# A change to a kernel

A Trainium2 kernel in raw Bass. Each change is traced through the code before it is run; then its result is given, and at the end why.

## The inputs

From the reference program:

~~~python
D_MODEL = 1024
BATCH = 1
SEQ = 256
DEPTH = 1
DEC_BATCH = 8
DEC_SEQ = 8
PAST_LEN = 2048
PAGE_SIZE = 128
D_CONF = D_MODEL
CONF_KERNEL = 31
D_SSM = D_MODEL
SSM_HEAD_DIM = 64
SSM_HEADS = D_SSM // SSM_HEAD_DIM
SSM_GROUPS = 2
SSM_HPG = SSM_HEADS // SSM_GROUPS
SSM_STATE = 128
SSM_CONV = 4
SSD_CHUNK = 128
XBC_DIM = D_SSM + 2 * SSM_GROUPS * SSM_STATE
D_MIX = D_CONF + D_SSM
IN_COLS = 2 * D_CONF + D_SSM + XBC_DIM + SSM_HEADS
MOE_GROUPS = 4
EXPERTS_PER_GROUP = 8
N_EXPERTS = MOE_GROUPS * EXPERTS_PER_GROUP
TOP_K_INNER = 2
D_EXPERT = D_MODEL // 2
EPS = 1e-6
kernel_name = 'hymba_conformer_ssd_hmoe_step'
~~~

The reference program's inputs, by name, type and shape:

~~~text
x_prompt: float32 [1, 256, 1024]
x_sample: float32 [8, 8, 1024]
state_conf_conv: float32 [1, 8, 30, 1024]
state_ssm_conv: float32 [1, 8, 3, 1536]
state_ssm: float32 [1, 8, 16, 64, 128]
ln_mix: float32 [1, 1024]
w_in: float32 [1, 1024, 4624]
conf_dw_w: float32 [1, 31, 1024]
conf_dw_b: float32 [1, 1024]
conf_ln_g: float32 [1, 1024]
conf_ln_b: float32 [1, 1024]
ssm_conv_w: float32 [1, 4, 1536]
ssm_conv_b: float32 [1, 1536]
ssm_dt_bias: float32 [1, 16]
ssm_a_log: float32 [1, 16]
ssm_d: float32 [1, 16]
ssm_norm_g: float32 [1, 1024]
w_out: float32 [1, 2048, 1024]
ln_ffn: float32 [1, 1024]
router_group_w: float32 [1, 1024, 4]
router_group_b: float32 [1, 4]
router_expert_w: float32 [1, 4, 1024, 8]
router_expert_b: float32 [1, 4, 8]
expert_w_gate: float32 [1, 32, 1024, 512]
expert_w_up: float32 [1, 32, 1024, 512]
expert_w_down: float32 [1, 32, 512, 1024]
ln_final: float32 [1024]
~~~

## The kernel

This version passes the check below. Parts that the changes do not touch are left out, as marked.

~~~python
from contextlib import ExitStack
import concourse.bass as bass
from concourse import mybir
ALU = mybir.AluOpType
ACT = mybir.ActivationFunctionType
AX = mybir.AxisListType
F32 = mybir.dt.float32
I32 = mybir.dt.int32
P = 128
D = 1024
KD = D // P
TP = 256
NB, TB = 8, 8
TS = NB * TB
T = TP + TS
TILES = [(0, 128), (128, 128), (256, 64)]
NC = D // P
KW = 31
HIST = KW - 1
SW = 4
SH = SW - 1
H, HD, NS, G = 16, 64, 128, 2
XBC = D + 2 * G * NS
XC_N = XBC // P
C_UA, C_UB, C_Z, C_X, C_DT = 0, D, 2 * D, 3 * D, 3 * D + XBC
SEQ_W = HIST + TB
U_W = HIST + TP + NB * SEQ_W
XSEQ_W = SH + TB
X_W = SH + TP + NB * XSEQ_W
EPS = 1e-6
NE, EG, NG = 32, 8, 4
FE = 512
CAP = 64
MAXPASS = T // CAP
NC_POOL = 6
BIG = 8192.0
R = 6
UNIT = 4096
UNITS = ["ub0", "ua0", "ub1", "ua1", "x0", "x1", "x2", "z0", "z1", "o0", "o1", "o2", "o3"]
N_MIX = len(UNITS)
def expert_units():
    units = []
    for i in range(NE // 2):
        units += [(m, 2 * i + j) for j in range(2) for m in range(2)]
        if i:
            units += [(2, 2 * i - 2), (2, 2 * i - 1)]
    return units + [(2, NE - 2), (2, NE - 1)]
EXPERT = expert_units()
E_AT = {unit: j for j, unit in enumerate(EXPERT)}
R_DWB, R_LNG, R_LNB, R_NG, N_PAR = KW, KW + 1, KW + 2, KW + 3, KW + 4
STATE_ORDER = [b + NB // 2 * j for b in range(NB // 2) for j in range(2)]
def bank_jobs():
    jobs = [(("xt", r, q), "dve") for r in range(3) for q in range(2)]
    for half in range(2):
        own = range(4 * half, 4 * half + 4)
        jobs += [(("in", "b", c), "act") for c in own]
        if half == 0:
            jobs += [(("par",), "act"), (("spar",), "act")]
            jobs += [(("cst", h, q), "act") for h in range(2) for q in range(2)]
        jobs += [(("in", "a", c), "act") for c in own]
    jobs += [(("in", "dt", 0), "act")]
    for c in range(XC_N):
        jobs += [(("in", "x", c), "act")]
        if c == 0:
            jobs += [(("dtT",), "act")]
        if c == 1:
            jobs += [(("ut", q), "act") for q in range(2)] + [(("us", q), "act") for q in range(2)]
    def z(c):
        return [(("in", "z", c), "act")]
    def scan_a(r):
        own = [(("xT", r, q), "dve") for q in range(2)] + [(("bc", r), "dve"), (("ac", r), "act")]
        return own + [(("seg", r, q), "act") for q in range(4)]
    jobs += z(0) + z(1)
    jobs += [(("xtail", q), "act") for q in range(3)] + [(("xs", q), "act") for q in range(3)]
    jobs += z(2) + [(("mean4",), "act")] + z(3) + [(("mean",), "dve")] + z(4)
    jobs += scan_a(0)[0:2] + z(5) + scan_a(0)[2:] + z(6) + [(("var4",), "act")] + scan_a(1) + [(("eb", q), "act") for q in range(2)]
    jobs += [(("var",), "act")] + z(7)
    jobs += [((kind, 0, q), "act") for kind in ("yd", "st") for q in range(2)]
    jobs += [(("xT2",), "dve"), (("bc2",), "dve"), (("ac2",), "act"), (("seg2",), "act")]
    jobs += [(("eb2", g), "act") for g in range(G)]
    jobs += [(("hpT", q), "act") for q in range(2)] + [(("st", 1, q), "dve") for q in range(2)]
    jobs += [(("yo", q), "dve") for q in range(2)] + [(("yd", 1, q), "dve") for q in range(2)]
    jobs += [(("yds", g), "dve") for g in range(G)]
    for b in STATE_ORDER:
        jobs += [(("h0T", b, 0), "act"), (("h0T", b, 1), "dve")]
    jobs += [(("yos",), "dve"), (("yoT",), "dve")]
    for c in range(2):
        jobs += [(("sts", c, q), "dve") for q in range(2)]
    jobs += [((name,), "act") for name in ("rms4", "rms14", "rms", "rms1")]
    for c in range(2, NC):
        jobs += [(("sts", c, q), "dve") for q in range(2)]
    jobs += [(("out", 0, q), "dve") for q in range(2)] + [(("out", 1, 0), "dve")]
    jobs += [(("h2", 0, q), "dve") for q in range(2)] + [(("out", 1, 1), "dve")]
    jobs += [(("h2", 1, q), "dve") for q in range(2)] + [(("outs",), "dve")]
    jobs += [(("lg",), "dve")] + [(("h2", 2, q), "dve") for q in range(2)]
    jobs += [(("lg2",), "dve"), (("rank",), "dve"), (("first",), "dve"), (("slots",), "dve")]
    return jobs
JOBS = bank_jobs()
J = {name: n for n, (name, _) in enumerate(JOBS)}
N_CONV = J[("ac", 0)]
OUT_JOBS = [("out", r, q) for r in range(2) for q in range(2)] + [("outs",)]
def bank_table():
    fixed = {("yos",): 2, ("mean",): 3}
    aside = {J[("mean",)]: [("mean",)], J[("h0T", 0, 0)]: [("yos",)], J[("yoT",)]: OUT_JOBS, J[("h2", 0, 0)]: [("lg",)]}
    until = {name: J[name] + 1 for name in (("yos",), ("lg",))}
    until.update({name: len(JOBS) for name in OUT_JOBS})
    until[("mean",)] = J[("seg", 0, 2)]
    banks, prev, last, held, own = [], [], {}, {}, {}
    b = -1
    for n, (name, _) in enumerate(JOBS):
        for wide in aside.get(n, []):
            k = 3 + OUT_JOBS.index(wide) if wide in OUT_JOBS else fixed.get(wide, (b + 1) % 8)
            while held.get(k, 0) > n:
                k = (k + 1) % 8
            own[wide], held[k] = k, until[wide]
            b = k
        if name in own:
            k = own[name]
        else:
            b = (b + 1) % (6 if n < N_CONV else 8)
            while held.get(b, 0) > n:
                b = (b + 1) % 8
            k = b
        banks.append(k)
        prev.append(last.get(k))
        last[k] = n
    return banks, prev
BANK, PREV = bank_table()
def moe_jobs():
    tokens = lambda i: [("tokens", (i, h), "xgt", 2 * i + h + 1) for h in range(2)]
    down = lambda i: [("down", 2 * i + j, "yo", 2 * i + j + 1) for j in range(2)]
    jobs = tokens(0)
    for i in range(NE // 2):
        jobs += [("gate", 2 * i + j, "hid", 2 * i + j + 1) for j in range(2)]
        jobs += tokens(i + 1) if i + 1 < NE // 2 else []
        jobs += down(i - 1) if i else []
        jobs += [("hidden", i, "hidt", i + 1)]
    return jobs + down(NE // 2 - 1)
MOE_JOBS = moe_jobs()
M = {(kind, at): n for n, (kind, at, _, _) in enumerate(MOE_JOBS)}
RANK = {}
for _who in ("act", "dve"):
    for _i, _n in enumerate([n for n, (_, who) in enumerate(JOBS) if who == _who]):
        RANK[_n] = _i
def build(nc, A, O):
    hn_dram = nc.dram_tensor("hn_scratch", (T, D), F32).ap()
    with ExitStack() as ctx:
        def sb(name, shape, dt=F32):
            return ctx.enter_context(nc.sbuf_tensor(name, shape, dt))
        sems = {}
        def S(name):
            if name not in sems:
                sems[name] = ctx.enter_context(nc.semaphore("s_" + name))
            return sems[name]
        bank = [ctx.enter_context(nc.psum_tensor(f"bank{i}", [P, 512], F32)) for i in range(8)]
        ring = sb("ring", [P, R, UNIT])
        xv = sb("x_v_y", [P, 3 * D + 2 * NC * T])
        xtf, vy = xv[:, 0:3 * D], xv[:, 3 * D:]
        xt = xtf.rearrange("p (r d) -> p r d", r=3)
        ra = sb("region_a", [P, NC * U_W + KD * T])
        rb = sb("region_b", [P, XC_N * X_W])
        zz = sb("zz", [P, NC, T])
        xcx = sb("xcx", [P, XC_N * (T + TS)])
        vv, yt = (vy[:, NC * T * i:NC * T * i + NC * T].rearrange("p (c t) -> p c t", c=NC) for i in range(2))
        xc = xcx[:, 0:XC_N * T].rearrange("p (c t) -> p c t", c=XC_N)
# ... lines 166 to 170 left out
        tri, later, before, ones = (masks[:, P * i:P * i + P] for i in range(4))
# ... lines 172 to 250 left out
        def moe(n):
            at[0] += n
            assert at[0] <= NC * U_W + KD * T
            return ra[:, at[0] - n:at[0]]
        r3 = lambda t: t.rearrange("p (r n) -> p r n", r=3)
        lg = r3(moe(3 * 36))
        ee = moe(2 * 3 * NE).rearrange("p (o u e) -> p o u e", o=2, u=3)
        tee = moe(2 * 3 * NE).rearrange("p (o u e) -> p o u e", o=2, u=3)
# ... lines 259 to 265 left out
        osel = zf[:, 0:2 * 3 * CAP].rearrange("p (o u s) -> p o u s", o=2, u=3)
        first = zf[:, 2048:2048 + 3 * P].rearrange("p (u s) -> p u s", u=3)
        first_off, first_at = (zf[:, 2048 + 3 * P + 6 * b:2048 + 3 * P + 6 * b + 6].rearrange("p (u j) -> p u j", u=3)
                               for b in range(2))
# ... lines 270 to 284 left out
        def job_bank(kind, at):
            return bank[M[kind, at] % 3]
        def job_free(pe, kind, at):
            n = M[kind, at]
            if n >= 3:
                pe.wait_ge(S(MOE_JOBS[n - 3][2]), MOE_JOBS[n - 3][3])
            return bank[n % 3]
        acc = bank[3:8]
        M_SSUM, M_G1, M_M1, M_M2, M_E, M_R, M_W1, M_W2, M_S1, M_S2, M_T, M_D = range(12)
        def toks(r):
            return slice(TILES[r][0], TILES[r][0] + TILES[r][1])
        def bc(ap, shape):
            return ap.to_broadcast(shape)
        def wait(eng, sem, value):
            if isinstance(value, int) and value <= 0:
                return
            eng.wait_ge(sem, value)
        def wait_apart(eng, sem, value):
            eng.wait_ge(S("ident"), 1)
            eng.wait_ge(sem, value)
        filled = S("filled")
        free = {"act": S("act_read"), "dve": S("dve_read")}
        def take(pe, *name):
            n = J[name]
            if PREV[n] is not None:
                pe.wait_ge(free[JOBS[PREV[n]][1]], RANK[PREV[n]] + 1)
            return bank[BANK[n]]
        def got(eng, *name):
            eng.wait_ge(filled, J[name] + 1)
            return bank[BANK[J[name]]]
        def read_of(name):
            n = J[name]
            return free[JOBS[n][1]], RANK[n] + 1
        def after_read(eng, *name):
            eng.wait_ge(*read_of(name))
        ring_in = [S(f"ring_in{s}") for s in range(R)]
        def landed(eng, unit):
            n = UNITS.index(unit)
            eng.wait_ge(ring_in[n % R], 16 * (n // R + 1))
            return ring[:, n % R, :]
# ... lines 325 to 329 left out
        def expert_landed(eng, m, e):
            j = E_AT[m, e]
            if j == n_slot - 2:
                eng.wait_ge(S("tenth_half"), 16)
            if j in (n_slot, n_slot + 1):
                eng.wait_ge(S("first_halves"), 32)
            eng.wait_ge(expert_in[j % n_slot], 16 * (j // n_slot + 1))
            return e_slot[j % n_slot]
# ... lines 338 to 341 left out
        def expert_src(m, e):
            w = [A["expert_w_gate"], A["expert_w_up"], A["expert_w_down"]][m % 3]
            v = w[0, e] if isinstance(e, int) else w[0, bass.ds(e, 1)].rearrange("e a b -> (e a) b")
            return v.rearrange("(p k) f -> p (k f)", p=P)
        @block.sync
        def _(sp_):
            def load_x(r, sem):
                t0, n = TILES[r]
                src = A["x_prompt"][0, t0:t0 + n, :] if r < 2 else A["x_sample"].rearrange("b t d -> (b t) d")
                sp_.dma_start(xt[0:n, r, :], src).then_inc(sem, 16)
# ... lines 352 to 354 left out
            last = {"ub0": ("in", "b", 3), "ua0": ("in", "a", 3), "ub1": ("in", "b", 7), "ua1": ("in", "a", 7),
                    "x0": ("in", "x", 3), "x1": ("in", "x", 7), "x2": ("in", "x", 11),
                    "z0": ("in", "z", 3), "z1": ("in", "z", 7)}
            col = {"ub": C_UB, "ua": C_UA, "x": C_X, "z": C_Z}
            def slot_free(n):
                if n >= R:
                    old = UNITS[n - R]
                    if old == "o3":
                        sp_.wait_ge(filled, J[("outs",)] + 1)
                    elif old[0] == "o":
                        sp_.wait_ge(S("wo_used"), int(old[1]) + 1)
                    else:
                        sp_.wait_ge(filled, J[last[old]] + 1)
            def load_unit(n):
                kind, i = UNITS[n][:-1], int(UNITS[n][-1])
                if kind == "o":
                    dst, src = ring[:, n % R, :].rearrange("p (c n) -> p c n", c=4), w_out[:, 4 * i:4 * i + 4, :]
                else:
                    c0 = col[kind] + 512 * i
                    dst, src = ring[:, n % R, :].rearrange("p (k c) -> p k c", k=KD), w_in[:, :, c0:c0 + 512]
                sp_.dma_start(dst, src).then_inc(ring_in[n % R], 16)
# ... lines 376 to 390 left out
            def load_expert(j):
                sp_.dma_start(e_slot[j % n_slot], expert_src(*EXPERT[j])).then_inc(expert_in[j % n_slot], 16)
            pair = lambda t, c: t[0, :, 2 * c:2 * c + 2].rearrange("b h p n -> (h p) b n")
            def load_states(half):
                slot_free(N_MIX + half)
                for c in range(4 * half, 4 * half + 4):
                    sp_.dma_start(h0[c], pair(A["state_ssm"], c)).then_inc(S(f"h0_in{half}"), 16)
# ... lines 398 to 405 left out
            sp_.dma_start(O["new_ssm_prompt"][0, 0].rearrange("(c h) p n -> (h p) c n", c=NC), hp)\
                .then_inc(S("hp_out"), 16)
            sp_.wait_ge(filled, J[("yos",)] + 1)
            load_unit(n_o0 + 1)
            sp_.wait_ge(S("v_norm"), 1)
# ... lines 411 to 431 left out
            for m in range(4, R):
                slot_free(N_MIX + m)
                load_expert(m + 2)
            sp_.wait_ge(filled, J[("lg2",)] + 1)
            load_expert(n_slot - 3)
            def load_half(j, h, sem):
                part = slice(UNIT // 2 * h, UNIT // 2 * h + UNIT // 2)
                sp_.dma_start(e_slot[j % n_slot][:, part], expert_src(*EXPERT[j])[:, part]).then_inc(sem, 16)
# ... lines 440 to 486 left out
            def link(ins):
                own[0] += 1
                ins.then_inc(S("pool_own"), 1)
                pool.wait_ge(S("pool_own"), own[0])
# ... lines 491 to 520 left out
            def gate(c):
                a_, s_ = uac[c % 2], sig[c % 4]
                after_read(pool, "in", "a", c)
                pool.tensor_tensor(u[:, c, HIST:HIST + TP], a_[:, 0:TP], s_[:, 0:TP], ALU.mult)
                link(pool.tensor_tensor(usc[:, c, :], a_[:, TP:T], s_[:, TP:T], ALU.mult))
                pool.tensor_copy(u_seq[:, c, :, HIST:], usc[:, c, :].rearrange("p (b t) -> p b t", b=NB))\
                    .then_inc(S("glu"), 1)
            def tap(k):
                if k == 0:
                    pool.wait_ge(*read_of(("cst", 1, 1)))
                    link(pool.tensor_tensor(acc, u_seq[:, :, :, 0:TB], w4(par, 0, NC), ALU.mult))
                    return link(pool.tensor_tensor(acc, acc, w4(par, R_DWB, NC), ALU.add))
                link(pool.tensor_tensor(tmp4, u_seq[:, :, :, k:k + TB], w4(par, k, NC), ALU.mult))
                if k < KW - 1:
                    return link(pool.tensor_tensor(acc, acc, tmp4, ALU.add))
                pool.wait_ge(filled, J[("us", 1)] + 1)
                out = vv[:, :, TP:T].rearrange("p c (b t) -> p c b t", b=NB)
                pool.tensor_tensor(out, acc, tmp4, ALU.add).then_inc(S("conv_s"), 1)
# ... lines 539 to 608 left out
            def carry_wait(w):
                pool.tensor_tensor(wait_word[:, w:w + 1], halfrow, halfrow, ALU.add)
# ... lines 611 to 638 left out
        def _(pe):
# ... lines 640 to 648 left out
            def project(name, unit, c):
                pt = take(pe, *name)
                if unit is None:
                    w, m = wdt, H
                else:
                    w, m = landed(pe, unit).rearrange("p (k c) -> p k c", k=KD)[:, :, P * c:P * c + P], P
                for k in range(KD):
                    ins = pe.matmul(pt[0:m, 0:T], w[:, k, :], ht[:, k, :], start=k == 0, stop=k == KD - 1)
                ins.then_inc(filled, 1)
# ... lines 658 to 708 left out
            def chunk_sums(name, chunks):
                pt = take(pe, name)
                for i, chunk in enumerate(chunks):
                    j = 32 * (i % 4)
                    ins = pe.matmul(pt[j:j + 32, 0:T], ones[:, 0:32], chunk, start=i < 4, stop=i >= len(chunks) - 4)
                ins.then_inc(filled, 1)
            def total(name, quarters):
                after_read(pe, name + "4")
                pe.matmul(take(pe, name)[:, 0:T], ones[:, :], quarters, start=True, stop=True).then_inc(filled, 1)
            def z_tile(c):
                project(("in", "z", c), f"z{c // 4}", c % 4)
            def scan_x(r):
                tt = toks(r)
                for q in range(2):
                    pe.wait_ge(S("xact"), q + 1)
                    pt = take(pe, "xT", r, q)
                    for k in range(4):
                        ins = pe.transpose(pt[:, P * k:P * k + P], xc[:, 4 * q + k, tt], ident[:, :])
                    ins.then_inc(filled, 1)
# ... lines 728 to 747 left out
            def scan_y(r):
                pe.wait_ge(S("mdone"), r + 1)
                for q in range(2):
                    pt = take(pe, "yd", r, q)
                    for k in range(4):
                        for hh in range(2):
                            hd = 2 * (4 * q + k) + hh
                            ins = pe.matmul(pt[64 * hh:64 * hh + 64, P * k:P * k + P],
                                            xdt[r][:, HD * hd:HD * hd + HD], seg[r][:, hd, :],
                                            start=True, stop=True)
                    ins.then_inc(filled, 1)
            def scan_states(r):
                pe.wait_ge(S("xw"), r + 1)
                for q in range(2):
                    pt = take(pe, "st", r, q)
                    for k in range(4):
                        c = 4 * q + k
                        ins = pe.matmul(pt[:, P * k:P * k + P], xw[r][:, P * c:P * c + P],
                                        bt[r][:, NS * q:NS * q + NS], start=True, stop=True)
                    ins.then_inc(filled, 1)
# ... lines 768 to 817 left out
            z_tile(3)
            total("mean", lnr)
            z_tile(4)
            scan_x(0)
# ... lines 822 to 865 left out
            pe.wait_ge(S("cm"), 1)
            yos = take(pe, "yos")
            def states_T(b):
                for q in range(2):
                    pt = take(pe, "h0T", b, q)
                    for k in range(4):
                        ins = pe.transpose(pt[:, P * k:P * k + P], h0[4 * q + k][:, b, :], ident[:, :])
                    ins.then_inc(filled, 1)
            for b in STATE_ORDER[0:2]:
                states_T(b)
            for i in range(NB // 2):
                for b in STATE_ORDER[2 * i + 2:2 * i + 4]:
                    states_T(b)
                for g in range(G):
                    for j in range(2):
                        b = STATE_ORDER[2 * i + j]
                        after_read(pe, "h0T", b, g)
                        rows, c0 = TS * g + 32 * j, TS * b + 32 * j
                        ins = pe.matmul(yos[rows:rows + 32, :], cm[:, g, c0:c0 + 32],
                                        h0t[(2 * i + j) % 4][:, 512 * g:512 * g + 512],
                                        start=i == 0, stop=i == NB // 2 - 1)
                ins.then_inc(S("yos_b") if i < NB // 2 - 1 else filled, 1)
            def sample_rows_T():
                after_read(pe, "yos")
                pt = take(pe, "yoT")
                for k in range(4):
                    ins = pe.transpose(pt[:, P * k:P * k + P], yob[:, P * k:P * k + P], ident[:, :])
                ins.then_inc(filled, 1)
            def state_update(c):
                g = c // 4
                pe.wait_ge(S("xw2"), 1)
                pe.wait_ge(S("bm"), 1)
                for q in range(2):
                    rows = slice(TS * g + 32 * q, TS * g + 32 * q + 32)
                    pt = take(pe, "sts", c, q)
                    pe.matmul(pt[:, :].rearrange("p (b n) -> p b n", b=4), xw2[rows, P * (c % 4):P * (c % 4) + P],
                              bm[rows, :, :], start=True, stop=True).then_inc(filled, 1)
            ob = [take(pe, "out", r, q) for r in range(2) for q in range(2)] + [take(pe, "outs")]
            def out_rows(c, r, q):
                w = landed(pe, f"o{c // 4}").rearrange("p (c n) -> p c n", c=4)[:, c % 4, 512 * q:512 * q + 512]
                mix = vv[:, c, toks(r)] if c < NC else yt[:, c - NC, toks(r)]
                dst = ob[2 * r + q][:, :] if r < 2 else ob[4][64 * q:64 * q + 64, :]
                return pe.matmul(dst, mix, w, start=c == 0, stop=c == 2 * NC - 1)
            for c in range(2 * NC - 4):
                if c < NC:
                    pe.wait_ge(S("v_done"), c + 1)
                if c == NC:
                    pe.wait_ge(S("y_done"), 1)
                for r in range(3):
                    for q in range(2):
                        ins = out_rows(c, r, q)
                if c % 4 == 3:
                    ins.then_inc(S("wo_used"), 1)
                if c == 0:
                    sample_rows_T()
                if 1 <= c < 3:
                    state_update(c - 1)
                if c == 2:
                    pe.wait_ge(S("ysq"), 1)
                    chunk_sums("rms4", [sq[:, k, :] for k in range(4)])
                    chunk_sums("rms14", [sq[:, 4 + k, :] for k in range(4)])
                if c == 3:
                    total("rms", rs[:, 0, :])
                    total("rms1", rs[:, 1, :])
                if 4 <= c < NC + 2:
                    state_update(c - 2)
            def last_chunks(r, halves):
                for c in range(2 * NC - 4, 2 * NC):
                    for q in halves:
                        ins = out_rows(c, r, q)
                ins.then_inc(filled, 1)
            def h2_T(r):
                n = TILES[r][1]
                pe.wait_ge(S("x2"), r + 1)
                for q in range(2):
                    pt = take(pe, "h2", r, q)
                    for k in range(4):
                        ins = pe.transpose(pt[:, P * k:P * k + n], xt[0:n, r, 4 * q + k:D:KD], ident[0:n, 0:n])
                    ins.then_inc(filled, 1)
            def logits(pt, r):
                t0, n = TILES[r]
                after_read(pe, "h2", r, 1)
                for k in range(KD):
                    ins = pe.matmul(pt[0:n, 36 * r:36 * r + 36], h2t[:, k, t0:t0 + n], wr[:, k, :],
                                    start=k == 0, stop=k == KD - 1)
                return ins
            for q in range(2):
                last_chunks(0, [q])
            last_chunks(1, [0])
            h2_T(0)
            last_chunks(1, [1])
            pe.wait_ge(S("wr_in"), 16 * 7)
            pt = take(pe, "lg")
            logits(pt, 0)
            h2_T(1)
            last_chunks(2, range(2))
            logits(pt, 1).then_inc(filled, 1)
            h2_T(2)
            logits(take(pe, "lg2"), 2).then_inc(filled, 1)
            def residual(r, halves=range(2)):
                n = TILES[r][1]
                pe.wait_ge(S("x2"), r + 1)
                for q in halves:
                    dst = acc[2 * r + q][:, :] if r < 2 else acc[4][TS * q:TS * q + TS, :]
                    ins = pe.matmul(dst, ident[0:n, 0:n], xt[0:n, r, 512 * q:512 * q + 512], start=True, stop=False)
                return ins
            residual(0)
            residual(1, [0])
            pe.wait_ge(S("chosen"), 1)
            pt = take(pe, "rank")
            def counts(m, r, to, n=1, **st):
                k = TILES[r][1]
                return pe.matmul(pt[:, NE * to:NE * (to + n)].rearrange("p (a e) -> p a e", e=NE), m[0:k, :],
                                 bc(aa[0:k, r:r + 1, :], [k, n, NE]), **st)
            counts(ones, 0, 1, 3, start=True, stop=False)
            counts(before, 0, 0, start=False, stop=False)
            counts(before, 1, 1, start=False, stop=False)
            counts(ones, 1, 2, 2, start=False, stop=False)
            counts(before, 2, 2, start=False, stop=False)
            counts(ones, 2, 3, start=False, stop=True).then_inc(filled, 1)
            residual(2)
            pe.wait_ge(S("first"), 1)
            pt = take(pe, "first")
            for r in range(3):
                n = TILES[r][1]
                ins = pe.matmul(pt[:, 0:1], first[0:n, r, :], tokid[0:n, r:r + 1], start=r == 0, stop=r == 2)
            ins.then_inc(filled, 1)
            residual(1, [1]).then_inc(S("kept"), 1)
            def slot_values(pt):
                for n_, (r, w) in enumerate([(r, w) for r in range(3) for w in range(2)]):
                    n = TILES[r][1]
                    for h in range(2):
                        ins = pe.matmul(pt[CAP * h:CAP * h + CAP, 0:2 * NE], osel[0:n, w, r, :],
                                        val[0:n, w, r, :, :].rearrange("p c e -> p (c e)"),
                                        start=n_ == 0, stop=n_ == 5)
                return ins
            pe.wait_ge(S("osel"), 1)
            slot_values(take(pe, "slots")).then_inc(filled, 1)
            after_read(pe, "first")
            pe.wait_ge(free["act"], len([1 for _, who in JOBS if who == "act"]))
            def tokens_T(i, h):
                to = job_free(pe, "tokens", (i, h))
                for k in range(4):
                    ins = pe.transpose(to[:, P * k:P * k + P], gat[:, 4 * h + k:D:KD], ident[:, :])
                ins.then_inc(S("xg_T"), 1)
            def tokens_T_more():
                for k in range(KD):
                    ins = pe.transpose(b_t[:, CAP * k:CAP * k + CAP], gat[0:CAP, k:D:KD], ident[0:CAP, 0:CAP])
                return ins
            def carry_wait():
                pe.transpose(b_t[:, 0:P], ident[:, :], ident[:, :])
            def gate_up(to, x, wg, wu, first=False):
                for k in range(KD):
                    st = dict(start=k == 0, stop=k == KD - 1)
                    if first and k == 4:
                        pe.wait_ge(S("xgt"), 2)
                    pe.matmul(to[0:CAP, :], x[:, k, :], wg[:, FE * k:FE * k + FE], **st)
                    ins = pe.matmul(to[CAP:P, :], x[:, k, :], wu[:, FE * k:FE * k + FE], **st)
                    if first and k == 3:
                        ins.then_inc(S("gu_half"), 1)
                return ins
            def hidden_T(i):
                to = job_free(pe, "hidden", i)
                pe.wait_ge(S("hid"), 2 * i + 2)
                for k in range(4):
                    ins = pe.transpose(to[:, P * k:P * k + P], hid_pair[:, k:FE:4], ident[:, :])
                ins.then_inc(S("hid_T"), 1)
            def hidden_T_more():
                for k in range(4):
                    ins = pe.transpose(b_t[:, CAP * k:CAP * k + CAP], hid[0][:, k:FE:4], ident[0:CAP, 0:CAP])
                return ins
            def down(to, x, wd):
                for k in range(4):
                    for q in range(2):
                        ins = pe.matmul(to[CAP * q:CAP * q + CAP, :], x[:, k, :],
                                        wd[:, D * k + 512 * q:D * k + 512 * q + 512], start=k == 0, stop=k == 3)
                return ins
            def down_half(to, x, wd, q):
                for k in range(4):
                    for h in range(2):
                        c0 = D * k + 512 * q + 256 * h
                        ins = pe.matmul(to[CAP * h:CAP * h + CAP, 0:256], x[:, k, :], wd[:, c0:c0 + 256],
                                        start=k == 0, stop=k == 3)
                return ins
            def expert_down(e):
                w_down = expert_landed(pe, 2, e)
                pe.wait_ge(S("hidt"), e // 2 + 1)
                down(job_free(pe, "down", e), hidt[:, :, own_half[e % 2]], w_down).then_inc(S("dn_done"), 1)
            def to_tile(rows, of, r, q, end=False):
                t0, n = TILES[r]
                dst = acc[2 * r + q][:, :] if r < 2 else acc[4][TS * q:TS * q + TS, :]
                return pe.matmul(dst, rows[:, t0:t0 + n], of[q][0:rows.shape[0], :], start=False, stop=end)
            PARTS = [(2, 0), (2, 1), (0, 0), (0, 1), (1, 0), (1, 1)]
            def to_tokens(rows, of, parts=PARTS):
                for r, q in parts:
                    ins = to_tile(rows, of, r, q)
                return ins
            yo_of = [yo[:, 512 * q:512 * q + 512] for q in range(2)]
            def combine_most(i):
                pe.wait_ge(S("places"), i + 1)
                pe.wait_ge(S("yo"), 2 * i + 2)
                to_tokens(back[i % 2], yo_of, PARTS[:-1])
            def combine_rest(i):
                to_tokens(back[i % 2], yo_of, PARTS[-1:]).then_inc(S("added"), 1)
            pe.wait_ge(S("gath"), 16)
            for h in range(2):
                tokens_T(0, h)
            after_read(pe, "slots")
            for i in range(NE // 2):
                for e in (2 * i, 2 * i + 1):
# ... lines 1076 to 1079 left out
                    pe.wait_ge(S("xgt"), 2 * i + 2 if e else 1)
                    gate_up(to, xgt[:, :, own_half[e % 2]], gate, up, first=e == 0).then_inc(S("gu_done"), 1)
                more = i + 1 < NE // 2
                if more:
# ... lines 1084 to 1186 left out
            def rows_out(dst, pt, q):
                act.activation(dst[:, 512 * q:512 * q + 512], pt[0:dst.shape[0], :], ACT.Copy)\
                    .then_inc(free["act"], 1)
# ... lines 1190 to 1213 left out
            def z_tile(c, func):
                act.activation(zz[:, c, :], got(act, "in", "z", c)[:, 0:T], func).then_inc(free["act"], 1)
            c4 = lambda t: t[:, :].rearrange("p (c i) -> p c i", c=4)
            def scan_a(r):
                act.activation(dte[:, r, :], got(act, "ac", r)[:, 0:H], ACT.Exp).then_inc(free["act"], 1)
                after_read(act, "ac", r)
                act.sem_inc(S("dte"), 1)
                for q in range(4):
                    act.activation(seg[r][:, 4 * q:4 * q + 4, :], c4(got(act, "seg", r, q)), ACT.Exp)\
                        .then_inc(free["act"], 1)
            def quarters(name, dst):
                act.activation(dst, got(act, name)[:, 0:T], ACT.Copy, scale=1.0 / 32).then_inc(free["act"], 1)
# ... lines 1226 to 1282 left out
            def v_silu(c):
                act.activation(vv[:, c, :], vv[:, c, :], ACT.Silu, scale=par[:, c, R_LNG:R_LNG + 1],
                               bias=par[:, c, R_LNB:R_LNB + 1]).then_inc(S("v_done"), 1)
# ... lines 1286 to 1302 left out
            def square2(r):
                n = TILES[r][1]
                act.wait_ge(S("x2"), r + 1)
                act.activation(zf[0:n, 0:D], xt[0:n, r, :], ACT.Square, accum_out=ssq[0:n, r:r + 1])\
                    .then_inc(S("sq2"), 1)
                act.wait_ge(S("sq2"), r + 1)
                act.activation(rst[:, r:r + 1], ssq[:, r:r + 1], ACT.Sqrt, scale=1.0 / D, bias=ssq[:, 7:8])\
                    .then_inc(S("rt2"), 1)
            def normed(r):
                n = TILES[r][1]
                act.wait_ge(S("rinv"), r + 1)
                act.activation(hn[0:n, r, :], xt[0:n, r, :], ACT.Copy, scale=rst[0:n, 3 + r:4 + r])\
                    .then_inc(S("hn"), 1)
# ... lines 1316 to 1324 left out
            def silu(e):
                b = e % 2
                act.wait_ge(S("gu_done"), e + 1)
                wait(act, S("hid"), e - 1)
                act.activation(sil[b], job_bank("gate", e)[0:CAP, :], ACT.Silu).then_inc(S("sil"), 1)
            def rows_back(e):
                act.wait_ge(S("dn_done"), e + 1)
                pt = job_bank("down", e)
                for q in range(2):
                    ins = act.activation(yo[own_half[e % 2], 512 * q:512 * q + 512],
                                         pt[CAP * q:CAP * q + CAP, :], ACT.Copy)
                ins.then_inc(S("yo"), 1)
# ... lines 1337 to 1357 left out
            def square3(m, i, to):
                act.wait_ge(S("summed"), i + 1)
                act.activation(junk, acc[m][:, :], ACT.Square, accum_out=to).then_inc(S("sq3"), 1)
                act.wait_ge(S("sq3"), i + 1)
            def part(to, of, rows):
                act.activation(to, of, ACT.Identity, scale=1.0 / D, bias=ssq[rows, 7:8]).then_inc(S("part3"), 1)
            def root(to, of, rest, n):
                act.wait_ge(S("part3"), n)
                act.activation(to, of, ACT.Sqrt, scale=1.0 / D, bias=rest).then_inc(S("rt3"), 1)
# ... lines 1367 to 1384 left out
        def _(dve):
            own = [0]
            def link(ins):
                own[0] += 1
                ins.then_inc(S("dve_own"), 1)
                dve.wait_ge(S("dve_own"), own[0])
            tt_ = lambda out, a, b, op: dve.tensor_tensor(out, a, b, op)
            stt = lambda out, a, s_, b, op0, op1: dve.scalar_tensor_tensor(out=out, in0=a, scalar=s_, in1=b,
                                                                           op0=op0, op1=op1)
            def x_scaled(r):
                n = TILES[r][1]
                dve.wait_ge(S("rt"), r + 1)
                link(dve.reciprocal(rst[:, 3 + r:4 + r], rst[:, r:r + 1]))
                dve.tensor_scalar(xt[0:n, r, :], xt[0:n, r, :], rst[0:n, 3 + r:4 + r], None, ALU.mult)\
                    .then_inc(S("xn"), 1)
            def x_gain(r):
                n = TILES[r][1]
                for q in range(2):
                    pt = got(dve, "xt", r, q)
                    v = pt[:, :].rearrange("p (k t) -> p k t", k=4)[:, :, 0:n]
                    tt_(ht[:, 4 * q:4 * q + 4, toks(r)], v,
                        bc(lnmix[:, 4 * q:4 * q + 4].unsqueeze(2), [P, 4, n]), ALU.mult).then_inc(free["dve"], 1)
# ... lines 1407 to 1413 left out
            def conv(src, dst, w, bias_row, taps, chunks, ready, sem, step, between=None):
                n = 0
                for c0 in range(0, chunks, 2):
# ... lines 1417 to 1419 left out
                    for k in range(taps):
                        for c in (c0, c0 + 1):
# ... lines 1422 to 1427 left out
                            else:
                                dve.wait_ge(step, n if k == taps - 1 and c > c0 else n - 1)
                                ins = stt(o, v, w[:, c, k:k + 1], acc, ALU.mult, ALU.add)
                            if k < taps - 1:
                                ins.then_inc(step, 1)
# ... lines 1433 to 1436 left out
            def softplus(c0):
                if c0 == 4:
# ... lines 1439 to 1441 left out
                    link(tt_(dtk[:, :, :], dtk[:, :, :], bc(dtb[:, :].unsqueeze(1), [P, 3, H]), ALU.add))
                    stt(sp[:, 0, :], d48, -1.0, d48, ALU.mult, ALU.max).then_inc(S("dt_abs"), 1)
                if c0 != 6:
                    return
# ... lines 1446 to 1452 left out
                for k in (15, 13, 11, 9, 7, 5, 3):
                    link(stt(poly, poly, 1.0 / k, sp[:, 2, :], ALU.add, ALU.mult))
                link(stt(poly, poly, 1.0, sp[:, 1, :], ALU.add, ALU.mult))
                link(dve.tensor_scalar(sp[:, 4, :], d48, 0.0, None, ALU.max))
                link(stt(d48, poly, 2.0, sp[:, 4, :], ALU.mult, ALU.add))
                link(stt(dta[:, :, :], dtk[:, :, :], -1.0, bc(alog[:, :].unsqueeze(1), [P, 3, H]),
                         ALU.mult, ALU.mult))
                for dst, src in ((dtk2, dtk), (dta2, dta)):
# ... lines 1461 to 1468 left out
            conv(xb, xc, spar, SW, SW, XC_N, lambda c: after_read(dve, "in", "x", c), S("xconv"), S("xtap"))
            pt = got(dve, "mean")
            stt(vv[:, :, :], bc(pt[:, 0:T].unsqueeze(1), [P, NC, T]), -1.0 / D, vv[:, :, :], ALU.mult, ALU.add)\
                .then_inc(free["dve"], 1)
            after_read(dve, "mean")
            dve.sem_inc(S("v_mean"), 1)
            c4 = lambda t: t[:, :].rearrange("p (c i) -> p c i", c=4)
            def scan_in(r):
                for q in range(2):
                    pt = got(dve, "xT", r, q)
                    tt_(xdt[r][:, 512 * q:512 * q + 512].rearrange("p (h c) -> p h c", h=8),
                        pt[:, :].rearrange("p (h c) -> p h c", h=8),
                        bc(dtk[:, r, 8 * q:8 * q + 8].unsqueeze(2), [P, 8, HD]), ALU.mult).then_inc(free["dve"], 1)
                pt = got(dve, "bc", r)
                dve.tensor_copy(bt[r], pt[:, 0:G * NS])
                tt_(cbm[r], pt[:, 256:512].rearrange("p (g i) -> p g i", g=G),
                    bc(tri[:, :].unsqueeze(1), [P, G, P]), ALU.mult).then_inc(free["dve"], 1)
            def scan_mul(r):
                after_read(dve, "bc", r)
                for q in range(4):
                    after_read(dve, "seg", r, q)
                    v = seg[r][:, 4 * q:4 * q + 4, :]
                    ins = tt_(v, v, bc(cbm[r][:, q // 2:q // 2 + 1, :], [P, 4, P]), ALU.mult)
                ins.then_inc(S("mdone"), 1)
# ... lines 1493 to 1515 left out
            for q in range(2):
                pt = got(dve, "st", 1, q)
                for k in range(4):
                    c = 4 * q + k
                    ins = stt(hp[:, c, :], hp[:, c, :], eb[:, c, P - 1:P], pt[:, P * k:P * k + P], ALU.mult, ALU.add)
                ins.then_inc(free["dve"], 1)
            after_read(dve, "st", 1, 1)
# ... lines 1523 to 1534 left out
            for c, b in enumerate(STATE_ORDER):
# ... lines 1536 to 1538 left out
                dve.tensor_copy(h0t[c % 4][:, 512:1024], pt[:, :]).then_inc(free["dve"], 1)
            pt = got(dve, "yos")
            tt_(h8(yob), h8(pt[:, :]), bc(eat.unsqueeze(2), [P, 8, HD]), ALU.mult).then_inc(free["dve"], 1)
            after_read(dve, "yds", 1)
# ... lines 1543 to 1546 left out
            def state_update(c):
                for q in range(2):
                    pt = got(dve, "sts", c, q)
                    for k in range(4):
                        b = 4 * q + k
                        v = h0[c][:, b, :]
                        ins = stt(v, v, ebd[:, c, b:b + 1], pt[:, P * k:P * k + P], ALU.mult, ALU.add)
                    ins.then_inc(free["dve"], 1)
                after_read(dve, "sts", c, 1)
                dve.sem_inc(S("h0_new"), 1)
            for c in range(NC):
                ins = stt(yt[:, c, :], xc[:, c, :], dsk[:, c:c + 1], yt[:, c, :], ALU.mult, ALU.add)
            link(ins)
            dve.wait_ge(S("z_done"), 1)
# ... lines 1561 to 1563 left out
                state_update(c)
            for g, name in enumerate(("rms", "rms1")):
                after_read(dve, name)
                link(dve.reciprocal(rs[:, g, :], rs[:, g, :]))
                for k in range(4):
                    c = 4 * g + k
                    ins = stt(yt[:, c, :], yt[:, c, :], par[:, c, R_NG:R_NG + 1], rs[:, g, :], ALU.mult, ALU.mult)
            ins.then_inc(S("y_done"), 1)
            for c in range(2, NC):
                state_update(c)
            dve.wait_ge(S("x_again"), 48)
            def out_add(r, halves):
                for q in halves:
                    pt = got(dve, "out", r, q)
                    v = xt[:, r, 512 * q:512 * q + 512]
                    tt_(v, v, pt[:, :], ALU.add).then_inc(free["dve"], 1)
                if q == 1:
                    after_read(dve, "out", r, 1)
                    dve.sem_inc(S("x2"), 1)
            def out_add_few():
                pt = got(dve, "outs")
                for q in range(2):
                    v = xt[0:TS, 2, 512 * q:512 * q + 512]
                    ins = tt_(v, v, pt[64 * q:64 * q + 64, :], ALU.add)
                ins.then_inc(free["dve"], 1)
                after_read(dve, "outs")
                dve.sem_inc(S("x2"), 1)
            def h2_gain(r):
                n = TILES[r][1]
                for q in range(2):
                    pt = got(dve, "h2", r, q)
                    v = pt[:, :].rearrange("p (k t) -> p k t", k=4)[:, :, 0:n]
                    tt_(h2t[:, 4 * q:4 * q + 4, toks(r)], v,
                        bc(lnffn[:, 4 * q:4 * q + 4].unsqueeze(2), [P, 4, n]), ALU.mult).then_inc(free["dve"], 1)
            def inverse(r):
                dve.wait_ge(S("rt2"), r + 1)
                dve.reciprocal(rst[:, 3 + r:4 + r], rst[:, r:r + 1]).then_inc(S("rinv"), 1)
            def biased(name, tiles):
                pt = got(dve, name)
                for r in tiles:
                    n = TILES[r][1]
                    dve.wait_ge(S("rinv"), r + 1)
                    ins = stt(lg[0:n, r, :], pt[0:n, 36 * r:36 * r + 36], rst[0:n, 3 + r:4 + r], rbias[0:n, :],
                              ALU.mult, ALU.add)
                ins.then_inc(free["dve"], 1)
                after_read(dve, name)
            out_add(0, range(2))
            inverse(0)
            out_add(1, [0])
            h2_gain(0)
            out_add(1, [1])
            link(dve.memset(lg[:, :, :], 0.0))
            inverse(1)
            h2_gain(1)
            dve.wait_ge(S("rconst"), 1)
            out_add_few()
            biased("lg", range(2))
            inverse(2)
            h2_gain(2)
            biased("lg2", [2])
            def col(n):
                return cols[:, n, :]
            def wide(n, w):
                return bc(cols[:, n, :].unsqueeze(2), [P, 3, w])
            def first_max(vals, w, mx, out, desc, tmp_):
                link(dve.tensor_reduce(col(mx), vals, AX.X, ALU.max))
                link(tt_(tmp_, vals, wide(mx, w), ALU.is_equal))
                link(tt_(tmp_, tmp_, bc(desc.unsqueeze(1), [P, 3, w]), ALU.mult))
                link(dve.tensor_reduce(col(M_T), tmp_, AX.X, ALU.max))
                link(tt_(out, tmp_, wide(M_T, w), ALU.is_equal))
            groups = lg[:, :, 0:NG]
            first_max(groups, NG, M_SSUM, og, desc4, t4)
            tt_(sg4, groups, wide(M_SSUM, NG), ALU.subtract).then_inc(S("g_in"), 1)
            by_group = lambda t: t.rearrange("p r (g e) -> p r g e", g=NG)
            of_group = bc(og.unsqueeze(3), [P, 3, NG, EG])
            link(tt_(by_group(t32), by_group(lg[:, :, NG:]), of_group, ALU.mult))
            link(dve.tensor_reduce(le, t32.rearrange("p r (g e) -> p r e g", g=NG), AX.X, ALU.add))
            first_max(le, EG, M_M1, o1, desc8, s8)
            link(stt(le, o1, -3.0e38, le, ALU.mult, ALU.add))
            first_max(le, EG, M_M2, o2, desc8, s8)
            tt_(col(M_D), col(M_M2), col(M_M1), ALU.subtract).then_inc(S("e_in"), 1)
            in_group = lambda t: bc(t.unsqueeze(2), [P, 3, NG, EG])
            link(tt_(s8, o1, o2, ALU.add))
            tt_(by_group(aa), in_group(s8), of_group, ALU.mult).then_inc(S("chosen"), 1)
            for w, oo in enumerate((o1, o2)):
                ins = tt_(by_group(ee[:, w]), in_group(oo), of_group, ALU.mult)
            link(ins)
            places_of = cols[:, M_S1:M_S2 + 1, :]
            dve.tensor_scalar(first_off, aa[:, :, 0:2], -BIG, BIG, ALU.mult, ALU.add).then_inc(S("first_off"), 1)
            pt = got(dve, "rank")
            dve.wait_ge(S("first_off"), 1)
            link(tt_(first_at, r3(pt[:, 0:3 * NE])[:, :, 0:2], first_off, ALU.add))
            tt_(first.rearrange("p u (j s) -> p u j s", j=2), bc(slotno.unsqueeze(1).unsqueeze(1), [P, 3, 2, CAP]),
                bc(first_at.unsqueeze(3), [P, 3, 2, CAP]), ALU.is_equal).then_inc(S("first"), 1)
            dve.tensor_copy(cnt, pt[:, 3 * NE:4 * NE])
            tt_(tee, ee, bc(r3(pt[:, 0:3 * NE]).unsqueeze(1), [P, 2, 3, NE]), ALU.mult).then_inc(free["dve"], 1)
            tt_(val[:, :, :, 0, :], ee, bc(tokid.unsqueeze(1).unsqueeze(3), [P, 2, 3, NE]), ALU.mult)
            dve.wait_ge(S("g_exp"), 1)
            link(dve.tensor_reduce(col(M_G1), sg4, AX.X, ALU.add))
            pt = got(dve, "first")
            dve.tensor_scalar(gpair[:, 0:1], pt[:, 0:1], BIG, None, ALU.add).then_inc(S("idx"), 1)
            link(dve.reciprocal(col(M_G1), col(M_G1)))
            dve.wait_ge(S("e_exp"), 1)
            link(dve.tensor_scalar(col(M_R), col(M_E), 1.0, None, ALU.add))
            link(dve.reciprocal(col(M_R), col(M_R)))
            link(tt_(col(M_W1), col(M_G1), col(M_R), ALU.mult))
            link(tt_(col(M_W2), col(M_W1), col(M_E), ALU.mult))
            tt_(val[:, :, :, 1, :], ee, bc(cols[:, M_W1:M_W2 + 1, :].unsqueeze(3), [P, 2, 3, NE]), ALU.mult)
            after_read(dve, "rank")
            link(dve.tensor_reduce(places_of, tee, AX.X, ALU.add))
            def slot_select():
                return tt_(osel.rearrange("p o u s -> p (o u) s"), bc(slotno.unsqueeze(1), [P, 6, CAP]),
                           bc(places_of.rearrange("p n r -> p (n r)").unsqueeze(2), [P, 6, CAP]), ALU.is_equal)
            slot_select().then_inc(S("osel"), 1)
            dve.wait_ge(S("idx"), 1)
            dve.sem_inc(free["dve"], 1)
            after_read(dve, "first")
            link(dve.tensor_reduce(cols[:, M_T, 0:1], cnt, AX.X, ALU.max))
            dve.tensor_copy(mcount, cols[:, M_T, 0:1]).then_inc(S("count_ready"), 1)
            def slot_indices(pt):
                dve.tensor_scalar(gidx[:, 0:NE], pt[:, 0:NE], BIG, None, ALU.add)
                dve.tensor_scalar(gtok[:, 0:NE], pt[:, 0:NE], BIG, None, ALU.add)
                return dve.tensor_copy(wsl[:, 0:NE], pt[:, NE:2 * NE])
            def pair_values(pt):
                for j in range(2):
                    rows = slice(CAP * j, CAP * j + CAP)
                    dve.tensor_scalar(pair_tok[rows, :], pt[rows, j:NE:2], BIG, None, ALU.add)
                    ins = dve.tensor_copy(pair_w[rows, :], pt[rows, NE + j:2 * NE:2])
                return ins
            def pair_indices(pt):
                for j in range(2):
                    rows = slice(CAP * j, CAP * j + CAP)
                    ins = dve.tensor_scalar(gpair[rows, 1:], pt[rows, 2 + j:NE:2], BIG, None, ALU.add)
                return ins
            pair_indices(got(dve, "slots")).then_inc(S("idx"), 1)
            slot_indices(got(dve, "slots"))
            pair_values(got(dve, "slots")).then_inc(free["dve"], 1)
            def tokens(i, h):
                dve.wait_ge(S("xg_T"), 2 * i + h + 1)
                src = job_bank("tokens", (i, h))
                tt_(xgt[:, 4 * h:4 * h + 4, :], src[:, :].rearrange("p (k s) -> p k s", k=4),
                    bc(lnffn[:, 4 * h:4 * h + 4].unsqueeze(2), [P, 4, P]), ALU.mult).then_inc(S("xgt"), 1)
            def tokens_more():
                return tt_(xgt_more, b_t[:, :].rearrange("p (k s) -> p k s", k=KD),
                           bc(lnffn[:, :].unsqueeze(2), [P, KD, CAP]), ALU.mult)
            for h in range(2):
                tokens(0, h)
            def places(b, tok, w):
                return dve.tensor_scalar(back[b], tokno, tok, w, ALU.is_equal, ALU.mult)
            for i in range(NE // 2):
                wait(dve, S("hid_T"), i)
# ... lines 1715 to 1723 left out
            def half_back(pt, q):
                for h in range(2):
                    ins = dve.tensor_copy(yo[own_half[1], 512 * q + 256 * h:512 * q + 256 * h + 256],
                                          pt[CAP * h:CAP * h + CAP, 0:256])
                return ins
# ... lines 1729 to 1761 left out
            def inverse3(i, r):
                dve.wait_ge(S("rt3"), i + 1)
                link(dve.reciprocal(rst[:, 3 + r:4 + r], rst[:, r:r + 1]))
            def scaled(dst, m, r, gain):
                stt(dst, acc[m][:, :], rst[:, 3 + r:4 + r], gain, ALU.mult, ALU.mult).then_inc(S("y_final"), 1)
            dve.wait_ge(S("gfin_in"), 48)
            for r in range(2):
# ... lines 1769 to 1773 left out
_INS = ["x_prompt", "x_sample", "state_conf_conv", "state_ssm_conv", "state_ssm", "ln_mix", "w_in", "conf_dw_w",
# ... lines 1775 to 1777 left out
_OUTS = [("y_prompt", (1, TP, D)), ("y_sample", (NB, TB, D)), ("new_conf_conv_prompt", (1, 1, HIST, D)),
# ... lines 1779 to 1781 left out
def kernel(**inputs):
# ... lines 1783 to 1786 left out
    arrays, ins, outs = {}, {}, {}
    for name in _INS:
        a = _np.ascontiguousarray(inputs[name])
        arrays[f"in_{name}"] = a
        ins[name] = nc.dram_tensor(f"in_{name}", a.shape, mybir.dt.from_np(a.dtype), kind="ExternalInput").ap()
    for name, shape in _OUTS:
        outs[name] = nc.dram_tensor(f"out_{name}", shape, F32, kind="ExternalOutput").ap()
# ... lines 1794 to 1797 left out
~~~

## The check

Each version is built for the chip and then run in the instruction-level simulator with its race detector on. The run must end, and the outputs must be finite and agree with the reference within bounds. A version can fail by a data race, a semaphore race, a deadlock, NaN or inf, wrong values, a read of memory that it has not written, or a refusal by the build. The simulator fills memory that was never written with NaN and refuses most reads of bytes that still belong to an earlier tile. The race detector takes semaphore waits and drains, with what follows from them, as order. Queue order serves between TensorE's matmuls and transposes, except in the row-tile case below; on another engine it does not order a compute instruction's write after an earlier compute instruction's read, whatever the distance. It also counts as data races, when nothing orders them, two engines on one PSUM bank and 32-partition quadrant, reads included; two matmuls from different row tiles of one tiling mode into one bank and quadrant; and two Pool instructions in which different Q7 cores both read or both write the same 16 partitions, the cores being counted from each operand's start partition. A wait on an engine's compute instruction covers its earlier compute instructions. Most reads of SBUF or PSUM bytes last written under another tensor's name are refused, padding included.

## Change 1, to the kernel above

~~~diff
--- before.py
+++ after.py
@@ -100,11 +100,14 @@
 N_CONV = J[("ac", 0)]
 OUT_JOBS = [("out", r, q) for r in range(2) for q in range(2)] + [("outs",)]
 def bank_table():
-    fixed = {("yos",): 2, ("mean",): 3}
+    fixed = {("yos",): 2, ("mean",): 3, ("h2", 2, 0): 1, ("h2", 2, 1): 2, ("lg2",): 0}
     aside = {J[("mean",)]: [("mean",)], J[("h0T", 0, 0)]: [("yos",)], J[("yoT",)]: OUT_JOBS, J[("h2", 0, 0)]: [("lg",)]}
+    for name in (("h2", 2, 0), ("h2", 2, 1), ("lg2",)):
+        aside[J[name]] = [name]
     until = {name: J[name] + 1 for name in (("yos",), ("lg",))}
     until.update({name: len(JOBS) for name in OUT_JOBS})
     until[("mean",)] = J[("seg", 0, 2)]
+    until.update({name: J[name] + 1 for name in aside.get(J[("lg2",)], []) + [("h2", 2, 0), ("h2", 2, 1)]})
     banks, prev, last, held, own = [], [], {}, {}, {}
     b = -1
     for n, (name, _) in enumerate(JOBS):
@@ -944,8 +947,9 @@
                     ins.then_inc(filled, 1)
             def logits(pt, r):
                 t0, n = TILES[r]
-                after_read(pe, "h2", r, 1)
                 for k in range(KD):
+                    if k % 4 == 0:
+                        after_read(pe, "h2", r, k // 4)
                     ins = pe.matmul(pt[0:n, 36 * r:36 * r + 36], h2t[:, k, t0:t0 + n], wr[:, k, :],
                                     start=k == 0, stop=k == KD - 1)
                 return ins
@@ -1618,8 +1622,8 @@
             dve.wait_ge(S("rconst"), 1)
             out_add_few()
             biased("lg", range(2))
+            h2_gain(2)
             inverse(2)
-            h2_gain(2)
             biased("lg2", [2])
             def col(n):
                 return cols[:, n, :]
@@ -1627,8 +1631,9 @@
                 return bc(cols[:, n, :].unsqueeze(2), [P, 3, w])
             def first_max(vals, w, mx, out, desc, tmp_):
                 link(dve.tensor_reduce(col(mx), vals, AX.X, ALU.max))
-                link(tt_(tmp_, vals, wide(mx, w), ALU.is_equal))
-                link(tt_(tmp_, tmp_, bc(desc.unsqueeze(1), [P, 3, w]), ALU.mult))
+                for r in range(3):
+                    ins = stt(tmp_[:, r, :], vals[:, r, :], col(mx)[:, r:r + 1], desc, ALU.is_equal, ALU.mult)
+                link(ins)
                 link(dve.tensor_reduce(col(M_T), tmp_, AX.X, ALU.max))
                 link(tt_(out, tmp_, wide(M_T, w), ALU.is_equal))
             groups = lg[:, :, 0:NG]
~~~

### Trace

1. The hunks, in order.
- `bank_table`: fixed banks 1, 2, 0 for `("h2",2,0)`, `("h2",2,1)`, `("lg2",)`, with `aside` and `until` entries. This touches `BANK` and `PREV` for these jobs and `BANK` for all later ones.
- `logits`: the single `after_read(pe, "h2", r, 1)` becomes one wait for half 0 at k=0 and one for half 1 at k=4.
- DVE: `h2_gain(2)` moves ahead of `inverse(2)`.
- `first_max`: two `tensor_tensor` instructions become three `scalar_tensor_tensor` instructions, one per tile r, into `tmp_`.

2. Bank table before the change, from `("yoT",)` on. At n = J[yoT], the five OUT_JOBS take banks 3 to 7, held until len(JOBS); b ends at 7. Banks 0, 1, 2 then rotate. yoT gets 0, sts(0,0) 1, sts(0,1) 2, sts(1,0) 0, sts(1,1) 1. rms4 gets 2, rms14 0, rms 1, rms1 2. The twelve remaining sts jobs run 0,1,2 four times, ending with b=2. At J[h2,0,0], `lg` is set aside: (2+1)=3 is held, and the walk reaches 0, so lg is bank 0, held until J[lg]+1. Then h2(0,0) is 1, h2(0,1) is 2, h2(1,0) is 1, h2(1,1) is 2. At h2(2,0), lg's hold is over (J[lg]+1 is not greater than n), so the old table gives h2(2,0) 0, h2(2,1) 1, lg2 2, rank 0, first 1, slots 2.

3. Bank table after the change. h2(2,0) is aside at its own n: fixed 1, and the hold on 1 is at most n, so bank 1, b=1. h2(2,1): bank 2, b=2. lg2: bank 0, b=0; `aside.get(J[("lg2",)], [])` is simply `[("lg2",)]`, so `until` has all three keys. Then rank is b=1, bank 1; first is bank 2; slots steps 3 to 7 (all held) and lands on bank 0. So the last three jobs rotate from 0, 1, 2 to 1, 2, 0.

4. Do the `take` waits still cover the jobs themselves? PREV of h2(2,0) is h2(1,0) in bank 1; of h2(2,1), h2(1,1) in bank 2; of lg2, lg in bank 0. rank follows h2(2,0), first follows h2(2,1), slots follows lg2. Each `take` waits on `free["dve"]` at RANK+1 of that job. JOBS order, and with it `filled` and RANK, is unchanged. Within JOBS the reuse is ordered.

5. What uses banks 0 to 2 after JOBS? `job_free` gives `bank[n % 3]` and waits only if n >= 3. MOE_JOBS starts with tokens(0,0) n=0 in bank 0, tokens(0,1) n=1 in bank 1, gate 0 n=2 in bank 2. These three take no wait inside `job_free`; the PE lines around them must cover the last readers of banks 0, 1 and 2.

6. The PE lines after `slot_values(take(pe, "slots")).then_inc(filled, 1)` are, in order: `after_read(pe, "first")`; the wait for all ACT reads; `pe.wait_ge(S("gath"), 16)`; `tokens_T(0, h)` for h=0, 1; and only then `after_read(pe, "slots")`. Before the change, tokens(0,0) followed rank (bank 0) and tokens(0,1) followed first (bank 1); both were covered by `after_read(pe, "first")`. The slots wait stood before gate 0, the first writer of the old slots bank 2.

7. Now slots is in bank 0. tokens_T(0,0) transposes into bank 0, four blocks of 128 columns on 128 partitions, ahead of `after_read(pe, "slots")`. Could DVE still be reading slots? DVE reads it in `pair_indices(got(dve, "slots"))`, in `slot_indices`, and last in `pair_values(...).then_inc(free["dve"], 1)`. That last increment is the slots read count, which PE awaits only afterwards.

8. Could another printed wait order those reads first? The first wait asks for RANK[first]+1, which DVE supplies with `dve.sem_inc(free["dve"], 1)` after `idx` reaches 1, before slots is read. The ACT wait counts ACT reads, and slots is a DVE job. The remaining candidate is `gath`. The gather for pair 0 needs `gpair[:, 0:1]`, which the "first" job writes with `.then_inc(S("idx"), 1)`; the second `idx` increment comes after `pair_indices`, for columns 1 on. The gather's own waits on Pool are left out. Even a wait for idx 2 would cover only `pair_indices`: `slot_indices` and `pair_values` come after that increment and are signalled solely by the `free["dve"]` increment. The position of `after_read(pe, "slots")` after `tokens_T` fits a gather that does not imply it.

9. The consequence: PE writes bank 0, quadrants 0 to 3, while DVE may read columns 0 to 63 of the same bank. The Trainium skill's PSUM page says that a TensorE write and a VectorE access on one bank and quadrant at once raise PSUM_COLLISION, and that nothing arbitrates. The token transposes also overwrite the slot columns, so late readers could get wrong indices. Nothing printed orders these two accesses.

10. The other two banks: tokens(0,1) in bank 1 follows rank, whose read precedes first's in RANK, so the first wait covers it. Gate 0 in bank 2 follows first, covered likewise.

11. `logits`: h2t chunks 0 to 3 come from half 0 of `h2_gain(r)`, chunks 4 to 7 from half 1. The waits at k=0 and k=4 name exactly those. Closed.

12. Moved `h2_gain(2)`: could it deadlock? It needs `filled` for h2(2,·); PE needs `x2` at 3, from `out_add_few`, which precedes it on DVE, and the lg work, whose inputs are also earlier. `inverse(2)` waits for `rt2` from ACT's `square2(2)`, which waits for `x2` and its own `sq2` value; the `rinv` that `normed(1)` waits for comes from `inverse(1)`, which is earlier on DVE; `biased("lg2")` still follows both `h2_gain(2)` and `inverse(2)`. No cycle appears in the printed lines.

13. `first_max`: `vals[:, r, :]` is [P,w], `col(mx)[:, r:r+1]` is a [P,1] fp32 scalar written before a `link`, and `desc` is [P,w]. Equal-then-multiply matches the old pair. The three writes are to distinct rows of `tmp_`, and the link on the last covers the earlier two before the reduce. Legal and ordered.

14. Weighing: the hunks in steps 11 to 13 hold. The bank rotation moves slots under tokens(0,0), whose only guard now comes after its write. The unseen Pool lines could save it only by having the first gather wait for the complete slots read, which would make PE's own wait redundant. The forecast is a data race in PSUM bank 0 between PE's `tokens_T(0,0)` and DVE's slots reads; wrong indices would be a secondary effect.

Verdict before the run: it fails with a data race (chance of passing: 4 in 100).

### Result

The version failed with a data race.

~~~text
PsumBankConflict: PSUM bank conflict (core 0): PE WRITE(bank0) and the earlier DVE READ(bank0) both use PSUM bank 0, partitions 0-31, and nothing orders them: the earlier instruction is DVE instruction #533 and engine PE is only synchronized with DVE instructions through #524.
Prior Instruction I-5241 : DVE TensorCopy out=[dt.float32@region_a_set+5796:[[7280, 64], [1, 16]]] in=[dt.float32@bank0_set+32:[[512, 64], [2, 16]]] 
Current Instruction I-2058 :  PE Matmult wait:S[s_gath]>=16 out=[dt.float32@bank0_set:[[512, 128], [1, 128]]] in=[dt.float32@ident_set:[[128, 128], [1, 128]], dt.float32@region_a_set+6141:[[7280, 128], [8, 128]]] start_tensor_calc=True stop_tensor_calc=True is_transpose=True tile_size=(128, 128) tile_position=(0, 0) 
~~~

## Trying a fix

Step 7 found it: I-2058 is the first transpose of `tokens_T(0, 0)` into bank 0. I-5241, DVE #533, is the `pair_w` copy in `pair_values`, j = 0 (column 32, step 2). PE holds DVE only through #524, since `after_read(pe, "slots")` comes later. Pinning `("rank",)` to bank 0 returns slots to bank 2.

~~~diff
--- before.py
+++ after.py
@@ -101,12 +101,12 @@
 OUT_JOBS = [("out", r, q) for r in range(2) for q in range(2)] + [("outs",)]
 def bank_table():
-    fixed = {("yos",): 2, ("mean",): 3, ("h2", 2, 0): 1, ("h2", 2, 1): 2, ("lg2",): 0}
+    fixed = {("yos",): 2, ("mean",): 3, ("h2", 2, 0): 1, ("h2", 2, 1): 2, ("lg2",): 0, ("rank",): 0}
     aside = {J[("mean",)]: [("mean",)], J[("h0T", 0, 0)]: [("yos",)], J[("yoT",)]: OUT_JOBS, J[("h2", 0, 0)]: [("lg",)]}
-    for name in (("h2", 2, 0), ("h2", 2, 1), ("lg2",)):
+    for name in (("h2", 2, 0), ("h2", 2, 1), ("lg2",), ("rank",)):
         aside[J[name]] = [name]
     until = {name: J[name] + 1 for name in (("yos",), ("lg",))}
     until.update({name: len(JOBS) for name in OUT_JOBS})
     until[("mean",)] = J[("seg", 0, 2)]
-    until.update({name: J[name] + 1 for name in aside.get(J[("lg2",)], []) + [("h2", 2, 0), ("h2", 2, 1)]})
+    until.update({name: J[name] + 1 for name in (("h2", 2, 0), ("h2", 2, 1), ("lg2",), ("rank",))})
     banks, prev, last, held, own = [], [], {}, {}, {}
     b = -1
~~~

At rank the hold on bank 0 ends exactly at its index, so rank takes 0, first 1 and slots 2, as before the change. The two token transposes then follow rank and first, both covered by `after_read(pe, "first")`, and gate 0 follows the slots wait. The new wait of rank on lg2's read precedes `chosen` on DVE, so no cycle arises. The early h2 banks, split waits and fused `first_max` stay; a hidden later fault is the remaining risk. Chance of passing: 92 in 100.

The patched version passed the check.

The pass confirms that bank 0 no longer holds slots when the first token transposes begin; the patched version was not run on a chip. The patch cures the fault by putting slots back in bank 2 behind the existing wait. It keeps every hunk of the change. Rank now waits for lg2's read, which `chosen` already implies on DVE, so that wait adds no order. The `logits`, `h2_gain` and `first_max` hunks passed together, none alone.

## Why change 1 failed

By the Trainium skill's PSUM page, and the check's own rule, a TensorE write and a VectorE read in one bank and quadrant must be ordered, whichever columns they touch. Before the change, gate 0 was the next writer of the slots bank, and `after_read(pe, "slots")` stood ahead of it. By that page a chip raises `PSUM_COLLISION` and colliding reads mostly return wrong data, so a chip would be harmed if the two overlap.

The trace in hindsight. The forecast was right, by the real cause. Steps 3 and 6 to 8 decided it, and they hold. Step 8 left open whether `gath` implies the slots read, since Pool's waits are not printed. The message settles it: the transpose carries the wait for `s_gath` at 16 and is still not ordered after that read. Step 14's possible rescue by Pool is thereby refuted. Steps 11 to 13 are supported by the patched version, which keeps those edits, though no run tested each alone.

To carry over. When a change repins some PSUM jobs in a rotating bank table, recompute the banks of all later jobs, up to the next phase that takes banks by its own fixed rule. Then check that the first writer of each bank there is ordered, by waits and what follows from them, after the last reads of that bank in the quadrants it writes.
